# A change to a kernel

A Trainium2 kernel in Tile. Each change is traced through the code before it is run; then its result is given, and at the end why.

## The inputs

From the reference program:

~~~python
D_MODEL = 2048
BATCH = 1
SEQ = 256
DEPTH = 1
N_Q_HEADS = 32
N_KV_HEADS = 4
GROUP = N_Q_HEADS // N_KV_HEADS
HEAD_DIM = 64
ATTN_WIDTH = N_Q_HEADS * HEAD_DIM
KV_WIDTH = N_KV_HEADS * HEAD_DIM
WINDOW = 128
BLOCK = 128
NEG_INF = -1e30
N_BUCKETS = 32
MAX_DISTANCE = 128
LRU_WIDTH = D_MODEL
LRU_BLOCKS = 16
LRU_BLOCK_W = LRU_WIDTH // LRU_BLOCKS
CONV_WIDTH = 4
LRU_C = 8.0
D_FF = 4 * D_MODEL
EPS = 1e-6
IN_SPLITS = (LRU_WIDTH, LRU_WIDTH, ATTN_WIDTH, KV_WIDTH, KV_WIDTH, D_MODEL, D_MODEL)
IN_WIDTH = sum(IN_SPLITS)
DEPTH_2 = 2
HEAD_DIM_2 = 128
H_FOX = 6
H_DSA = 6
H_MEM = 4
D_FOX = H_FOX * HEAD_DIM_2
D_DSA = H_DSA * HEAD_DIM_2
D_MEMG = H_MEM * HEAD_DIM_2
D_MIX = D_FOX + D_DSA + D_MEMG
IDX_HEADS = 16
IDX_DIM = 64
INDEX_TOPK = 256
N_MEM = 256
Q_BLOCK = 128
ROPE_THETA = 10000.0
LN_EPS = 1e-5
ALPHA = (2 * DEPTH_2) ** 0.25
BETA = (8 * DEPTH_2) ** -0.25
NEG = -1e30
N_IN = sum(SPLITS)
_drawn_inputs = setup_inputs
def setup_inputs(seed=0):
    out = dict(first_inputs(seed))
    for name, value in second_inputs(seed + 1).items():
        if name != "x":
            out[name + "_2"] = value
    return out
def setup_inputs(seed=0):
    import zlib
    import numpy as np
    out = dict(_drawn_inputs(seed))
    spreads = {}
    factors = {'norm1_g': 8.0,
     'conv_b': 5.41,
     'lru_wa': 2.68,
     'lru_ba': 8.0,
     'lru_bx': 8.0,
     'attn_sinks': 8.0,
     'rel_bias': 3.42,
     'norm2_g': 5.761,
     'final_g': 2.689,
     'mem_2': 3.666,
     'b_forget_2': 40.752,
     'w_mem_kv_2': 3.523}
    for name, (base, spread) in spreads.items():
        noise = np.random.default_rng([zlib.crc32(name.encode()), seed]).standard_normal(out[name].shape)
        drawn = base * np.exp(spread * noise) if base else spread * noise
        out[name] = __import__('jax').numpy.asarray(drawn.astype(out[name].dtype))
    for name, factor in factors.items():
        out[name] = (out[name] * factor).astype(out[name].dtype)
    return out
~~~

## The kernel

This version passes the check below. Parts that the changes do not touch are left out, as marked.

~~~python
import math
from collections import deque
from contextlib import ExitStack
import numpy as np
import concourse.bass as bass
import concourse.tile as tile
from concourse import mybir
from concourse.masks import make_identity
F32 = mybir.dt.float32
F32R = mybir.dt.float32r
AF = mybir.ActivationFunctionType
OP = mybir.AluOpType
AX = mybir.AxisListType
P = 128
S = 256
D = 2048
KC = D // P
BIG = -1e30
LOW = -3e38
RAW = 3
HALF = 4
T4 = 5
SEGS = [(0, 8), (8, 16)]
MODE_A = 3
RATE = 0.5
PE_WAIT = 8
SKEW = 32
ALPHA = 4.0 ** 0.25
GELU = math.sqrt(2.0 / math.pi)
V_NAMES = ["norm1_g", "conv_w0", "conv_w1", "conv_w2", "conv_w3", "conv_b", "lru_ba", "lru_bx",
           "lru_lambda", "norm2_g", "final_g", "ln_gain0", "ln_gain1", "ln_bias0", "ln_bias1"]
V_AT = {n: 16 * i for i, n in enumerate(V_NAMES)}
V_BADA = 16 * len(V_NAMES)
V_W = V_BADA + 96
C_MASK, C_RC, C_RS, C_IC, C_IS, C_KS, C_DELTA = 0, 256, 512, 768, 1024, 1280, 1536
C_W = 1542
ORDER_2 = (["misc"] + [f"iq{i}" for i in range(8)] + [f"dq{i}" for i in range(6)]
           + [f"dk{i}" for i in range(6)] + [f"dv{i}" for i in range(6)]
           + [f"mq{i}" for i in range(4)] + [f"fq{i}" for i in range(6)]
           + [f"fk{i}" for i in range(6)] + [f"fv{i}" for i in range(6)]
           + [f"dg{i}" for i in range(6)] + [f"mg{i}" for i in range(4)]
           + [f"fg{i}" for i in range(6)])
BASE_2 = dict(fq=0, fk=768, fv=1536, fg=2304, f_logit=3072, dq=3078, dk=3846, dv=4614, dg=5382,
              iq=6150, ik=7174, iw=7238, mq=7254, mg=7766)
ORDER_1 = ([f"{a}{4 * g + i}" for g in range(4) for a in ("lx", "lg") for i in range(4)]
           + ["k0", "k1", "v0", "v1"] + [f"q{i}" for i in range(16)])
BASE_1 = dict(lx=0, lg=2048, q=4096, k=6144, v=6400, ga=6656, gb=8704)
class Unit:
    def __init__(self, src, rhs, evac, kc0=0, nk=KC, mode=2, load=None):
        self.rhs, self.evac, self.kc0, self.nk, self.mode = rhs, evac, kc0, nk, mode
        self.load = load or Load(src, nk)
        self.at = self.load.units * nk
        self.load.units += 1
        self.load.native = mode == 4
class Load:
    def __init__(self, src, nk):
        self.src, self.nk, self.units, self.raw, self.tag, self.done = src, nk, 0, None, "w", []
    @property
    def blocks(self):
        return self.units * self.nk
    @property
    def pieces(self):
        return 0 if self.native else (self.blocks + 7) // 8
class Job:
    def __init__(self, gen):
        self.gen, self.wants, self.over, self.after = gen, None, False, 0
    def step(self, now=0):
        try:
            self.wants = next(self.gen)
            self.after = now + PE_WAIT
        except StopIteration:
            self.over = True
class Net:
    def __init__(self, ctx, tc, t, out, taps=None):
        self.tc, self.nc, self.t, self.out, self.taps = tc, tc.nc, t, out, taps or {}
        pool = lambda name, **kw: ctx.enter_context(tc.tile_pool(name=name, bufs=1, **kw))
        self.sb = pool("sb")
        self.pp = pool("pp", space=bass.MemoryType.PSUM)
        self.dr = pool("dr", space=bass.MemoryType.DRAM)
        self.entries = []
        self.conc = 2
        self.n = 0
    def tile(self, shape, tag, bufs, dtype=F32):
        self.n += 1
        return self.sb.tile(shape, dtype, tag=tag, name=f"{tag}_{self.n}", bufs=bufs)
    def one(self, shape, name, dtype=F32):
        return self.sb.tile(shape, dtype, tag=name, name=name, bufs=1)
    def b32(self, shape, dtype=F32):
        return self.tile(shape, "b32", 3, dtype)
    def pair(self):
        return self.b32([P, KC, 2 * S], F32R)
    def b16(self, shape):
        return self.tile(shape, "b16", 2)
    def t4(self, shape):
        return self.tile(shape, "t4", T4)
    def t1(self):
        return self.tile([P, S], "t1", 6)
    def sm(self, w=16):
        return self.tile([P, 16], "sm", 8)[:, :w]
    def bank(self):
        self.n += 1
        return self.pp.tile([P, 512], F32, tag="sd", name=f"sd_{self.n}", bufs=5)
    def tt(self, out, a, b, op):
        self.nc.vector.tensor_tensor(out, a, b, op=op)
    def ts(self, out, a, s1, op0, s2=None, op1=None):
        if s2 is None:
            self.nc.vector.tensor_scalar(out, a, s1, None, op0=op0)
        else:
            self.nc.vector.tensor_scalar(out, a, s1, s2, op0=op0, op1=op1)
    def stt(self, out, a, s, b, op0, op1, accum=None):
        self.nc.vector.scalar_tensor_tensor(out, a, s, b, op0=op0, op1=op1, accum_out=accum)
    def act(self, out, a, func, **kw):
        self.nc.scalar.activation(out, a, func, **kw)
    def split(self, dst, src):
        n = dst.shape[-1] // 2
        hi = dst[..., :n]
        self.act(hi, src, AF.Copy)
        self.tt(dst[..., n:], src, hi.bitcast(F32), OP.subtract)
    def vec(self, name):
        return self.vecs[:, V_AT[name]:V_AT[name] + 16]
    def tap(self, name, ap):
        if name in self.taps:
            self.nc.sync.dma_start(self.taps[name], ap)
    def W(self, *a, **k):
        self.entries.append(("W", [Unit(*a, **k)]))
    def K(self, units):
        for u in units[1:]:
            u.load.tag = "t4"
        self.entries.append(("W", units))
    def G(self, col, early=False):
        self.entries.append(("G", (col, early)))
    def L(self, dst, src):
        self.entries.append(("L", (dst, src)))
    def X(self, fn, end=False):
        self.entries.append(("E" if end else "X", fn))
    def task(self, gen, first=False):
        self.tasks.insert(0 if first else len(self.tasks), Job(gen))
    def advance(self, pe, tasks=True):
        for job in self.evacs + (self.tasks[:self.conc] if tasks else []):
            if (job.wants == "pe") == pe and (not pe or self.now >= job.after):
                job.step(self.now)
        self.evacs = [j for j in self.evacs if not j.over]
        self.tasks = [j for j in self.tasks if not j.over]
    def flush(self):
        while self.evacs:
            for job in self.evacs:
                job.step()
            self.evacs = [j for j in self.evacs if not j.over]
    def drain(self, n=0):
        self.flush()
        while len(self.tasks) > n:
            for job in self.tasks[:self.conc]:
                job.step()
            self.tasks = [j for j in self.tasks if not j.over]
    def run(self):
        self.evacs, self.tasks, self.now = [], [], 0
        loads, conv = [], []
        for i, (kind, e) in enumerate(self.entries):
            if kind == "W":
                new = [u.load for u in e if u.at == 0]
                loads += new
                conv += [(i, x, p) for p in range(2) for x in new if p < x.pieces]
            elif kind in "GL":
                loads.append((kind, e))
                if kind == "G":
                    conv.append((i, e, 0))
        tiles = {}
        at = dict(load=0, conv=0, out=0, early=0, pieces=0)
        def load():
            while at["load"] < len(loads):
                e = loads[at["load"]]
                if isinstance(e, Load):
                    if at["out"] == RAW:
                        return
                    at["out"] += 1
                    e.raw = self.tile([P, D], "raw", RAW)
                    dst = e.raw[:, :e.blocks * P]
                    if e.units == 1:
                        self.nc.sync.dma_start(dst, e.src.rearrange("p k n -> p (k n)"))
                    else:
                        self.nc.sync.dma_start(dst.rearrange("p (u x) -> p u x", u=e.units),
                                               e.src.rearrange("u p k n -> p u (k n)"))
                elif e[0] == "L":
                    self.nc.sync.dma_start(e[1][0](), e[1][1])
                else:
                    col, early = e[1]
                    src = self.t["w_ada"][col]
                    if early:
                        if at["early"] == HALF - 1:
                            return
                        at["early"] += 1
                        pair = self.tile([P, 1024], "wh", HALF), self.tile([P, 1024], "wl", HALF)
                        for n, x in enumerate(pair):
                            self.nc.sync.dma_start(x, src[:, n * 1024:(n + 1) * 1024])
                        tiles[e[1]] = pair
                    else:
                        if at["out"] == RAW:
                            return
                        at["out"] += 1
                        tiles[e[1]] = self.tile([P, D], "raw", RAW)
                        self.nc.sync.dma_start(tiles[e[1]], src)
                at["load"] += 1
        def freed(what="out"):
            at[what] -= 1
            load()
        def product(e):
            col, early = e
            x = tiles.pop(e)
            dst = self.mod[:, col:col + 1]
            if early:
# ... lines 211 to 218 left out
        def convert(until, pieces):
            while at["conv"] < len(conv):
                i, e, p = conv[at["conv"]]
                if isinstance(e, tuple):
                    if i > until or e not in tiles:
                        return
                    at["conv"] += 1
                    product(e)
                    continue
                if e.raw is None:
                    return
                if e.tag == "w":
                    if at["pieces"] >= pieces:
                        return
                    at["pieces"] += 1
                    wh, wl = self.tile([P, 1024], "wh", HALF, F32R), self.tile([P, 1024], "wl", HALF, F32R)
                else:
                    wh, wl = (self.tile([P, 1024], "t4", T4, F32R) for _ in range(2))
                at["conv"] += 1
                src = e.raw[:, p * 1024:min(p * 1024 + 1024, e.blocks * P)]
                n = src.shape[-1]
                self.act(wh[:, :n], src, AF.Copy)
                self.tt(wl[:, :n], src, wh[:, :n].bitcast(F32), OP.subtract)
                e.done.append((wh, wl))
                if p == e.pieces - 1:
                    freed()
        load()
        order = [i for i, (kind, e) in enumerate(self.entries) if kind == "W"]
        later = dict(zip(order, order[2:] + [1 << 30] * 2))
        used, credit = 0, 0
        for i, (kind, e) in enumerate(self.entries):
            if kind in "XE":
                self.more = lambda: convert(i, used + HALF)
                if kind == "X":
                    self.more()
                else:
                    convert(i, 0)
                e()
                self.more()
            if kind != "W":
                continue
            u = e[0]
            end = u.at + u.nk
            need = 0 if u.mode == 4 else (end + 7) // 8 - u.at // 8
            own = 0 if u.mode == 4 else u.load.pieces - u.at // 8 if end == u.load.blocks else end // 8 - u.at // 8
            convert(i, used + need)
            self.advance(True)
            ps = self.mm(e)
            self.now += len(e) * e[0].nk
            for u in e:
                if u.mode == 4:
                    freed()
            nxt = next((k for k, _ in self.entries[i + 1:] if k in "WE"), "E")
            for n in range(2):
                credit += e[0].nk * len(e)
                self.advance(False, credit >= KC)
                credit -= KC * (credit >= KC)
                convert(later[i], used + HALF + ((own * (n + 1) + 1) // 2 if nxt == "W" else 0))
            used += own
            for u, p in zip(e, ps):
                parts = [p[:, :S]] + ([p[:, S:]] if u.mode == 2 else [])
                self.evacs.append(Job(u.evac(parts)))
        self.drain()
    def mm(self, units):
        mm = self.nc.tensor.matmul
        out = []
        for u in units:
            self.n += 1
            out.append(self.pp.tile([P, 512], F32, tag="mm", name=f"mm_{self.n}", bufs=3))
        for k in range(units[0].nk):
            for u, ps in zip(units, out):
                rhs = u.rhs()[:, u.kc0 + k]
                first, last = k == 0, k == u.nk - 1
                if u.mode == 4:
                    mm(ps[:, :S], u.load.raw[:, k * P:(k + 1) * P], rhs, start=first, stop=last)
                    continue
                at = u.at + k
                wh, wl = (x[:, at % 8 * P:at % 8 * P + P] for x in u.load.done[at // 8])
                if u.mode == 2:
                    mm(ps, wh, rhs, start=first, stop=False)
                else:
                    mm(ps[:, :S], wh, rhs[:, :S], start=first, stop=False)
                    mm(ps[:, :S], wh, rhs[:, S:], start=False, stop=False)
                mm(ps[:, :S], wl, rhs[:, :S], start=False, stop=last)
        return out
    def total(self, parts, out=None):
        if len(parts) == 1:
            if out is None:
                return parts[0]
            self.act(out, parts[0], AF.Copy)
            return out
        t = self.t1()
        self.act(t, parts[1], AF.Copy)
        yield
        out = t if out is None else out
        self.tt(out, t, parts[0], OP.add)
        return out
    def column_sums(self, accs):
        b = self.bank()
        last = len(accs[0]) - 1
        for n, acc in enumerate(accs):
            for qt in range(2):
                c = 2 * n + qt
                for m in range(last + 1):
                    self.nc.tensor.matmul(b[:, c:c + 1], acc[m][:, qt * P:(qt + 1) * P], self.ones[:, 0:1],
                                          start=m == 0, stop=m == last)
        return b
    def over_partitions(self, dst, col):
        for qt in range(2):
            self.nc.tensor.matmul(dst[:, qt * P:(qt + 1) * P], col[:, qt:qt + 1].to_broadcast([P, P]), self.ident,
                                  start=True, stop=True)
    def rsqrt(self, v, eps):
        w = self.sm(8)
        u, y, z = w[:, 0:2], w[:, 2:4], w[:, 4:6]
        self.ts(u, v, eps, OP.add)
        self.act(y, u, AF.Sqrt)
        self.nc.vector.reciprocal(y, y)
        self.tt(z, y, y, OP.mult)
        self.stt(z, u, -0.5, z, OP.mult, OP.mult)
        self.stt(y, z, 1.5, y, OP.add, OP.mult)
        return y
    def rms(self, acc):
        b = self.column_sums([acc])
        y = self.rsqrt(b[:, 0:2], 1e-6)
        r = self.bank()[:, :S]
        self.over_partitions(r, y)
        return r
    def warm_sqrt(self):
        self.act(self.zero2, self.zero, AF.Sqrt)
    def attend(self, seg, scores, bias, sink, values, done):
# ... lines 349 to 359 left out
        for j in range(2):
            for qt, keys, at in seg:
                c = 2 * j + qt
                if bias is None:
                    nc.vector.tensor_reduce(mx[:, c:c + 1], ss[j][:, at:at + keys], axis=AX.X, op=OP.max)
                else:
                    nc.vector.tensor_tensor_reduce(s[:, j, at:at + keys], ss[j][:, at:at + keys],
                                                   bias(j, qt, keys), 1.0, LOW, OP.add, OP.max,
                                                   mx[:, c:c + 1])
        if sink is None:
# ... lines 370 to 422 left out
    def start(self):
# ... lines 424 to 455 left out
        self.kvm = self.dr.tile([2, 2, P, 1024], F32, tag="kvm", name="kvm")
# ... lines 457 to 494 left out
    def chunks(self, first, affine, last):
        got = {}
        for n in range(KC + 2):
            if n < KC:
                got[n] = first(n)
            if n >= 1 and n - 1 < KC:
                affine(n - 1, got[n - 1])
            if n >= 2:
                last(n - 2, got.pop(n - 2))
    def small(self):
# ... lines 505 to 511 left out
        x, e, s, z, acc, l = (self.sm() for _ in range(6))
# ... lines 513 to 528 left out
        self.skew = self.dr.tile([32, SKEW, 384], F32, tag="skew", name="skew")
        nc.scalar.dma_start(self.skew, rows[:32, None, :384].to_broadcast([32, SKEW, 384]))
    def log1p(self, out, e, s, z, acc):
        self.ts(s, e, 2.0, OP.add)
        self.nc.vector.reciprocal(s, s)
        self.tt(s, s, e, OP.mult)
        self.tt(z, s, s, OP.mult)
        self.ts(acc, z, 1.0 / 15, OP.mult)
        for n in (13, 11, 9, 7, 5, 3):
            self.stt(acc, acc, 1.0 / n, z, OP.add, OP.mult)
        self.stt(acc, acc, 1.0, s, OP.add, OP.mult)
        self.ts(out, acc, 2.0, OP.mult)
    def to_rows(self, vt, dst, c):
        yield "pe"
        b = self.bank()
        for kt in range(2):
            self.nc.tensor.transpose(b[:, kt * P:(kt + 1) * P], vt[:, kt * P:(kt + 1) * P], self.ident)
        yield
        self.act(dst[:, :, c:c + P], b[:, :S].rearrange("p (a b) -> p a b", a=2), AF.Copy)
# ... lines 548 to 562 left out
    def split_begin(self):
        self.part = self.b32([P, 32, S])
    def part_unit(self, name, seg, first, last, load):
        kind, n = name[:2], int(name[2:])
        part = lambda: self.part[:, n + 16 * (kind == "lg")]
        def evac(parts):
            yield
            v = parts[0]
            if first:
                self.act(part(), v, AF.Copy)
            elif not last:
                self.tt(part(), part(), v, OP.add)
            else:
                yield from (self.lx_done if kind == "lx" else self.lg_done)(n, part(), v)
# ... lines 577 to 614 left out
    def lru_group(self, g):
# ... lines 616 to 618 left out
        w = [self.tile([P, 4, P], "lw", 1), self.scr[:, 7680:].rearrange("p (a b) -> p a b", a=4)]
# ... lines 620 to 622 left out
        for _ in range(3):
# ... lines 624 to 671 left out
    def k_unit(self, n):
        def evac(parts):
            yield
            if n == 0:
                kv = self.tile([P, 1542], "blk", 1)
                self.kd = kv[:, :1024].rearrange("p (a b) -> p a b", a=4)
                self.va = kv[:, 1024:1536].rearrange("p (a b) -> p a b", a=2)
            k = yield from self.total(parts)
            yield
            for j in range(2):
                for d in range(2):
                    self.act(self.kd[64 * d:64 * d + 64, 2 * n + j], k[64 * j:64 * j + 64], AF.Copy)
        return evac
    def v_unit(self, n):
        def evac(parts):
            yield
            v = yield from self.total(parts, self.t1())
            yield from self.to_rows(v, self.va, n * P)
        return evac
    def q_unit(self, n):
        def evac(parts):
            yield
            if n == 0:
                self.q = self.b16([P, KC, S])
                self.attp = None
                self.attended = []
            q = yield from self.total(parts)
            yield
            self.act(self.q[:, n], q, AF.Copy, scale=0.125)
            self.task(self.local_attention(n))
        return evac
# ... lines 703 to 713 left out
        def scores(j, qt, keys, out):
            r = slice(64 * j, 64 * j + 64)
            nc.tensor.matmul(out, self.q[r, n, qt * P:(qt + 1) * P], self.kd[r, g, :keys], start=True, stop=True)
        def values(j, o):
            return lambda kt: self.va[:, kt, 64 * g:64 * g + 64], o[64 * j:64 * j + 64, :S]
        def done(o):
            if self.attp is None:
                self.act(self.q[:, n], o[:, :S], AF.Copy)
                self.attended.append(n)
            else:
                self.split(self.attp[:, n], o[:, :S])
        yield from self.attend([(0, P, 0), (1, S, P)], scores, lambda j, qt, keys: bt[:, j, S - keys:],
                               (self.sinks[:, 2 * n:2 * n + 2], self.sinks[:, 32 + 2 * n:34 + 2 * n]), values, done)
    def block1(self):
        t = self.t
        mem = [(l, i) for l in range(2) for i in range(8)]
        gs = deque(x for kc in range(KC) for x in (16 + kc, kc))
        done = [0]
        def g(n, early=False):
            for _ in range(n):
                if gs:
                    self.G(gs.popleft(), early)
                    if len(gs) % 2 == 0:
                        kc = done[0]
                        done[0] += 1
                        self.X(lambda kc=kc: self.task(self.h_chunk(kc)))
# ... lines 740 to 752 left out
        def whole(name):
            self.W(t["w_in"][ORDER_1.index(name)], lambda: self.h, unit[name[0]](int(name[1:])), mode=3)
        rest = deque(range(32, 96))
        owed = [0.0]
        def some(rate):
            owed[0] += rate
            while owed[0] >= 1 and rest:
                owed[0] -= 1
                self.G(rest.popleft())
# ... lines 762 to 780 left out
        def ga_evac(n):
            def evac(parts):
                yield
                th = yield from self.total(parts)
                yield
                self.act(self.part[:, 16 + n], th, AF.Tanh, scale=0.5)
            return evac
        def ya_evac(n):
            def evac(parts):
                yield
                v = yield from self.total(parts)
                yield
                ya = self.part[:, 16 + n]
                self.stt(ya, ya, 1.0, v, OP.add, OP.mult)
            return evac
        def gb_evac(n):
            def evac(parts):
                yield
                th = yield from self.total(parts)
                yield
                self.act(self.part[:, n], th, AF.Tanh, scale=0.5)
            return evac
        def yb_evac(n):
            def evac(parts):
                yield
                if n == 0:
                    self.mg = self.pair()
                v = yield from self.total(parts)
                m = self.t1()
                self.stt(m, self.part[:, n], 1.0, v, OP.add, OP.mult)
                self.tt(m, m, self.part[:, 16 + n], OP.add)
                yield
                self.act(self.mg[:, n, :S], m, AF.Copy)
                yield
                self.tt(self.mg[:, n, S:], m, self.mg[:, n, :S].bitcast(F32), OP.subtract)
            return evac
        def wo_evac(n):
            def evac(parts):
                yield
                if n == 14:
                    self.warm_sqrt()
                x = self.x[:, n]
                for p in parts:
                    self.stt(x, p, self.gate1[:, n:n + 1], x, OP.mult, OP.add)
                yield from self.squares(n)
            return evac
# ... lines 827 to 829 left out
        def lru_ready():
            self.flush()
            self.lru_over = getattr(self, "lru_over", False)
            self.tap("h", self.h[:, :, :S].bitcast(F32))
            while not self.lru_over:
                for job in self.tasks[:self.conc]:
                    job.step()
                self.tasks = [j for j in self.tasks if not j.over]
# ... lines 838 to 841 left out
        def att_pair():
            self.tap("rec", self.rec[:, :, :S].bitcast(F32))
            self.attp = self.pair()
            done = list(self.attended)
            def convert():
                for n in done:
                    self.split(self.attp[:, n], self.q[:, n])
                    yield
            self.task(convert())
# ... lines 851 to 855 left out
        def att_ready():
            self.drain()
            self.x = self.b16([P, KC, S])
            self.nc.scalar.dma_start(self.x, t["xT"])
# ... lines 860 to 863 left out
        def merged_ready():
            self.flush()
            self.tap("att", self.attp[:, :, :S].bitcast(F32))
            self.tap("merged", self.mg[:, :, :S].bitcast(F32))
            self.tap("mod0", self.mod[:, :48])
            self.gate1 = self.one([P, 16], "gate1")
            self.tt(self.gate1, self.mod[:, 32:48], self.vecs[:, V_BADA + 32:V_BADA + 48], OP.add)
            self.ts(self.gate1, self.gate1, 0.5, OP.mult)
# ... lines 872 to 884 left out
            def first(kc):
                v = self.t1()
                self.tt(v, self.x[:, kc], r, OP.mult)
                return v
            def affine(kc, v):
                if kc % 3 == 2:
                    self.ts(v, v, a[:, kc:kc + 1], OP.mult, m[:, 48 + kc:49 + kc], OP.add)
                else:
                    self.act(v, v, AF.Identity, scale=a[:, kc:kc + 1], bias=m[:, 48 + kc:49 + kc])
                self.act(self.h[:, kc, :S], v, AF.Copy)
            def last(kc, v):
                self.tt(self.h[:, kc, S:], v, self.h[:, kc, :S].bitcast(F32), OP.subtract)
# ... lines 897 to 933 left out
        def ff1(c):
            units = [(t["w_ff1"][16 * c + n], h, f1_evac(c, n)) for n in range(16)]
            if c == 0:
                self.K([Unit(*u) for u in units[:2]])
                units = units[2:]
            for u in units:
                some(0.55)
                self.W(*u)
        def ff2(c):
            for n in range(16):
                self.W(t["w_ff2"][c, n], lambda: hid[c], f2_evac(c, n))
        def gate2():
            self.load_cons()
            self.gate2 = self.one([P, 16], "gate2")
            self.tt(self.gate2, self.mod[:, 80:96], self.vecs[:, V_BADA + 80:V_BADA + 96], OP.add)
            self.xs = self.b16([P, KC, S])
        ff1(0)
        ff1(1)
        while rest:
            self.G(rest.popleft())
        self.X(gate2)
        ff2(0)
# ... lines 956 to 961 left out
    def squares(self, n):
        x = self.x[:, n]
        if n == 0:
            self.act(self.r1, x, AF.Square)
            return
        q = self.t1()
        self.act(q, x, AF.Square)
        if n == 15:
            self.sq = q
            return
        yield
        self.tt(self.r1, self.r1, q, OP.add)
    def rope(self, out, v, c, s, scale=None):
        w = self.t1()
        k = {} if scale is None else dict(scale=scale)
        self.act(w[:64], v[64:], AF.Copy, **k)
        self.act(w[64:], v[:64], AF.Copy, **k)
        if scale is None:
            self.tt(out, v, c, OP.mult)
        else:
            self.stt(out, v, scale, c, OP.mult, OP.mult)
        yield
        self.tt(w, w, s, OP.mult)
        self.tt(out, out, w, OP.add)
    def load_cons(self):
        cons = self.tile([P, 1542], "blk", 1)
        self.nc.scalar.dma_start(cons, self.t["cons"])
        at = lambda c, n=S: cons[:, c:c + n]
        self.mask, self.rc, self.rs, self.ic, self.isn = (at(c) for c in (C_MASK, C_RC, C_RS, C_IC, C_IS))
        self.ks, self.delta = at(C_KS), at(C_DELTA, 6)
    def layer(self, l):
        nc, t = self.nc, self.t
        L = {}
        def begin():
            if l == 0:
# ... lines 997 to 1001 left out
                def residual():
                    for n in range(0, 16, 4):
                        yield
                        for m in range(n, n + 4):
                            self.tt(self.x[:, m], self.x[:, m], self.r1, OP.mult)
                    self.tap("xb2", self.x)
                self.task(residual())
            a, b, w = self.b32([P, 8192]), self.b32([P, 8192]), self.b16([P, 4096])
            rows = lambda x, at, n: x[:, at * S:(at + n) * S].rearrange("p (a b) -> p a b", a=n)
            L.update(dq=rows(a, 0, 6), dk=rows(a, 6, 6), kmem=rows(a, 12, 4), iq=rows(a, 16, 8),
                     fq=rows(a, 16, 6), fk=rows(a, 22, 6), mq=rows(a, 28, 4))
            two = lambda at, n: b[:, at:at + 2 * n].rearrange("p (a b) -> p a b", a=2)
            L.update(dv=two(0, 768), fv=two(1536, 768), vmem=two(3072, 512), y=rows(b, 16, 16))
            L.update(kpad=w[:, 0:512].rearrange("p (a b) -> p a b", a=2), sc=w[:, 512:896], sel=w[:, 896:1280],
                     wi=w[:, 1280:1312], cl=w[:, 1536:1792], cr=w[:, 1792:2048],
                     rel=[w[:, 2048:2560], w[:, 2560:3072]], csh=w[:, 3072:3328], s12=w[:, 3328:3840],
                     s4=w[:, 3840:4096])
            nc.scalar.dma_start(L["kmem"], self.kvm[l, 0].rearrange("p (a b) -> p a b", a=4))
            nc.scalar.dma_start(L["vmem"], self.kvm[l, 1].rearrange("p (a b) -> p a b", a=2))
# ... lines 1021 to 1025 left out
        def whole(parts, out=None, scale=None):
            if l == 0:
                v = yield from self.total(parts, self.t1())
                out = v if out is None else out
                if scale is None:
                    self.tt(out, v, self.r1, OP.mult)
                else:
                    self.stt(out, v, scale, self.r1, OP.mult, OP.mult)
                return out
            if scale is None:
                return (yield from self.total(parts, self.t1() if out is None else out))
            v = yield from self.total(parts)
            self.ts(out, v, scale, OP.mult)
            return out
        def misc_evac(parts):
            yield
            v = yield from whole(parts)
            k, w = self.t1(), self.t1()
            yield
            self.act(w[0:32], v[32:64], AF.Copy)
            self.act(w[32:64], v[0:32], AF.Copy)
            u, z = self.t1(), self.t1()
            self.act(u[0:16], v[96:112], AF.Copy, scale=0.25)
            self.act(z[0:6], v[64:70], AF.Copy)
            self.tt(k[:64], v[:64], self.ic[:64], OP.mult)
            yield
            self.tt(w[:64], w[:64], self.ks[:64], OP.mult)
            self.tt(k[:64], k[:64], w[:64], OP.add)
            self.ts(z[0:6], z[0:6], self.bfor[:, l:l + 1], OP.add)
            self.task(forget(z))
            yield "pe"
            b = self.bank()
            for qt in range(2):
                nc.tensor.transpose(b[:, 16 * qt:16 * qt + 16], u[0:16, qt * P:(qt + 1) * P], self.ident[:16, :16])
            yield
            for d in range(2):
                self.act(L["kpad"][32 * d:32 * d + 32, d], k[0:32], AF.Copy)
                self.act(L["kpad"][64 + 32 * d:96 + 32 * d, d], k[32:64], AF.Copy)
            nc.vector.tensor_copy(L["wi"], b[:, :32])
        def forget(z):
            e, r, q, acc = (self.t1()[:6] for _ in range(4))
            z = z[:6]
            yield
            self.stt(e, z, -1.0, z, OP.mult, OP.max)
            yield
            self.act(e, e, AF.Exp, scale=-1.0)
            yield
            self.log1p(r, e, r, q, acc)
            self.stt(z, z, 0.0, r, OP.min, OP.subtract)
            nc.gpsimd.memset(q, 1.0)
            yield
            nc.vector.tensor_tensor_scan(L["cl"][0:6], q, z, 0.0, OP.mult, OP.add)
            yield
            self.act(L["cr"][32:38], L["cl"][0:6], AF.Copy, scale=-1.0)
        def index():
            for i in range(8):
                yield "pe"
                bs = []
                for qt in range(2):
                    keys = (qt + 1) * P
                    b = self.bank()
                    o = b[:, :2 * keys].rearrange("p (a b) -> p a b", a=2)
                    nc.tensor.matmul(o, L["iq"][:, i, qt * P:(qt + 1) * P], L["kpad"][:, :, :keys],
                                     start=True, stop=True)
                    bs.append(b)
                yield
                for qt in range(2):
                    keys = (qt + 1) * P
                    self.act(L["rel"][qt][:, :2 * keys], bs[qt][:, :2 * keys], AF.Relu, scale=0.125)
                yield
                for qt in range(2):
                    keys, at = (qt + 1) * P, qt * P
                    for d in range(2):
                        w = L["wi"][:, 16 * qt + 2 * i + d:16 * qt + 2 * i + d + 1]
                        base = self.mask[:, S - keys:] if i == 0 and d == 0 else L["sc"][:, at:at + keys]
                        self.stt(L["sc"][:, at:at + keys], L["rel"][qt][:, d * keys:(d + 1) * keys], w, base,
                                 OP.mult, OP.add)
            for r in range(8):
                for at, keys in ((0, P), (P, S)):
                    m = self.sm(8)
                    nc.vector.max(m, L["sc"][:, at:at + keys])
                    nc.vector.match_replace(L["sc"][:, at:at + keys], m, L["sc"][:, at:at + keys], LOW)
                yield
            self.ts(L["sel"], L["sc"], LOW, OP.is_equal, 1.0, OP.subtract)
            for at, keys in ((0, P), (P, S)):
                self.stt(L["sel"][:, at:at + keys], L["sel"][:, at:at + keys], -BIG, self.mask[:, S - keys:],
# ... lines 1112 to 1114 left out
        def heads(q, k, v, h, y):
            def scores(j, qt, keys, out):
                nc.tensor.matmul(out, L[q][:, h + j, qt * P:(qt + 1) * P], L[k][:, h + j, :keys],
                                 start=True, stop=True)
            def values(j, o):
                return lambda kt: L[v][:, kt, (h + j) * P:(h + j + 1) * P], o[:, j * S:(j + 1) * S]
            def done(o):
                self.act(L["y"][:, y + h:y + h + 2], o.rearrange("p (a b) -> p a b", a=2), AF.Copy)
            return scores, values, done
        def dsa(h):
            scores, values, done = heads("dq", "dk", "dv", h, 6)
            while "indexed" not in L:
                yield
            yield from self.attend(causal, scores, lambda j, qt, keys: L["sel"][:, qt * P:qt * P + keys],
                                   None, values, done)
        def mem(h):
            scores, values, done = heads("mq", "kmem", "vmem", h, 12)
            yield from self.attend([(0, S, 0), (1, S, S)], scores, None, None, values, done)
        def fox(h):
            _, values, done = heads("fq", "fk", "fv", h, 0)
            rh = []
            for j in range(2):
                r = self.t1()
                self.ts(r, L["cr"], self.delta[:, h + j:h + j + 1], OP.mult)
                rh.append(r)
            def scores(j, qt, keys, out):
                nc.tensor.matmul(out, L["fq"][:, h + j, qt * P:(qt + 1) * P], L["fk"][:, h + j, :keys],
                                 start=True, stop=False)
                nc.tensor.matmul(out, L["cl"][:, qt * P:(qt + 1) * P], rh[j][:, :keys], start=False, stop=True)
            yield from self.attend(causal, scores, lambda j, qt, keys: self.mask[:, S - keys:], None, values, done)
        scale = P ** -0.5
        def evac(kind, n):
            def iq(parts):
                yield
                v = yield from whole(parts)
                yield
                yield from self.rope(L["iq"][:, n], v, self.ic, self.isn)
                if n == 7:
                    self.task(index())
            def dq(parts):
                yield
                v = yield from whole(parts)
                yield
                yield from self.rope(L["dq"][:, n], v, self.rc, self.rs, scale)
            def dk(parts):
                yield
                v = yield from whole(parts)
                yield
                yield from self.rope(L["dk"][:, n], v, self.rc, self.rs)
            def v(parts):
                yield
                x = yield from whole(parts)
                yield from self.to_rows(x, L[kind], n * P)
                if n == 5:
                    for h in (0, 2, 4):
                        self.task((dsa if kind == "dv" else fox)(h))
            def fk(parts):
                yield
                yield from whole(parts, L["fk"][:, n])
            def q(parts):
                yield
                yield from whole(parts, L[kind][:, n], scale)
                if kind == "mq" and n == 3:
                    self.task(mem(0))
                    self.task(mem(2))
            def gate(parts):
                yield
                at = n + dict(fg=0, dg=6, mg=12)[kind]
                g = yield from whole(parts)
                th = self.t1()
                yield
                self.act(th, g, AF.Tanh, scale=0.5)
                yield
                y = L["y"][:, at]
                self.stt(g, th, 1.0, g, OP.add, OP.mult)
                self.stt(y, g, 0.5, y, OP.mult, OP.mult)
                if kind == "fg":
                    yield
                    self.split(L["yp"][:, at], y)
            return dict(misc=misc_evac, iq=iq, dq=dq, dk=dk, dv=v, fv=v, fk=fk, fq=q, mq=q, dg=gate, mg=gate,
                        fg=gate)[kind]
        def pairs():
            for n in range(6, 16):
                self.split(L["yp"][:, n], L["y"][:, n])
                yield
        def before_fg():
            self.drain()
            L["yp"] = self.pair()
            self.task(pairs())
        units = []
        for i, name in enumerate(ORDER_2):
            kind = name.rstrip("0123456789")
            unit = (t["w_in_2"][l, i], lambda: self.xp, evac(kind, int(name[len(kind):] or 0)))
            if name == "fg0":
                self.X(before_fg)
            elif name in ("dq0", "fq0", "dg0"):
                self.X(self.flush)
            if l == 1 and i < 2:
                units.append(Unit(*unit))
                if i == 1:
                    self.K(units)
            else:
                self.W(*unit)
        def after():
            self.drain()
            self.tap(f"ycat{l}", L["y"])
        def sums(n):
            d = self.x[:, n]
            if n == 15:
                self.sq = self.t1()
                self.act(self.sq, d, AF.Square)
            elif n:
                self.tt(L["s12"][:, :S], L["s12"][:, :S], d, OP.add)
                q = self.t1()
                self.act(q, d, AF.Square)
                yield
                self.tt(L["s12"][:, S:], L["s12"][:, S:], q, OP.add)
            else:
                self.act(L["s12"][:, :S], d, AF.Copy)
                self.act(L["s12"][:, S:], d, AF.Square)
        def first_sums():
            s4, x = L["s4"], self.x
            self.tt(s4, x[:, 0], x[:, 1], OP.add)
            self.tt(s4, s4, x[:, 2], OP.add)
            self.tt(s4, s4, x[:, 3], OP.add)
            yield "pe"
            b = self.bank()
            nc.tensor.matmul(b[:, :S], self.ones, s4, start=True, stop=True)
            yield
            self.act(L["csh"], b[:, :S], AF.Copy, scale=4.0)
            for n in range(4):
                yield
                self.tt(x[:, n], x[:, n], L["csh"], OP.subtract)
                yield from sums(n)
        def o_evac(n):
            def evac(parts):
# ... lines 1251 to 1260 left out
                if n > 3:
                    while "shift" not in L:
                        yield
                    self.tt(z, z, L["csh"], OP.subtract)
                    yield
                    yield from sums(n)
# ... lines 1267 to 1270 left out
        def norm():
            self.flush()
            s1, s2 = L["s12"][:, :S], L["s12"][:, S:]
            b = self.column_sums([[s1, self.x[:, 15]], [s2, self.sq]])
            w = self.sm()
# ... lines 1276 to 1288 left out
            def first(n):
                u = self.t1()
                self.tt(u, x[:, n], mr[:, :S], OP.subtract)
                self.tt(u, u, mr[:, S:], OP.mult)
                return u
            def affine(n, u):
                self.act(self.x[:, n], u, AF.Identity, scale=gain[:, n:n + 1], bias=bias[:, n:n + 1])
                if l == 0:
                    self.act(self.xp[:, n, :S], self.x[:, n], AF.Copy)
                elif n % 4 == 3:
                    nc.sync.dma_start(self.out.rearrange("(k p) t -> p k t", p=P)[:, n - 3:n + 1],
                                      self.x[:, n - 3:n + 1])
            def last(n, u):
                if l == 0:
                    self.tt(self.xp[:, n, S:], self.x[:, n], self.xp[:, n, :S].bitcast(F32), OP.subtract)
# ... lines 1304 to 1306 left out
def body(tc, t, out, taps=None, blocks=2):
    with ExitStack() as ctx:
        net = Net(ctx, tc, t, out, taps)
        ctx.enter_context(tc.manual_schedule())
        net.start()
        net.block1()
        if blocks > 1:
            for l in range(2):
                net.layer(l)
        net.run()
def tiled(w):
    k, n = w.shape
    return np.ascontiguousarray(w.reshape(k // P, P, n // P, P).transpose(2, 1, 0, 3))
def feat(x):
    return np.ascontiguousarray(x.T.reshape(KC, P, S).transpose(1, 0, 2))
# ... lines 1322 to 1326 left out
    def table(half):
        f = (np.float32(10000.0) ** (-np.arange(half, dtype=np.float32) / np.float32(half))).astype(np.float32)
        a = pos[:, None] * f[None, :]
        return np.cos(a).T.astype(np.float32), np.sin(a).T.astype(np.float32)
# ... lines 1331 to 1340 left out
def buckets():
    rel = 255 - np.arange(384)
    ok = (rel >= 0) & (rel < 128)
    r = np.clip(rel, 0, 127)
    large = 16 + (np.log(np.maximum(r, 1).astype(np.float32) / np.float32(16)) / np.float32(math.log(8.0))
                  * np.float32(16)).astype(np.int32)
    b = np.where(r < 16, r, np.minimum(large, 31))
    hot = np.zeros((32, 768), np.float32)
    hot[b[ok], np.arange(384)[ok]] = 1.0
    hot[:, 384:] = np.where(ok, 0.0, BIG)
    return hot
# ... lines 1352 to 1354 left out
        kind = name.rstrip("0123456789")
# ... lines 1356 to 1393 left out
def kernel(**inputs):
    import concourse.bacc as bacc
    from concourse.bass_utils import run_bass_kernel_spmd
    nc = bacc.Bacc("TRN2", target_bir_lowering=False, num_devices=1, dynamic_dma_scratch_size=1024)
    arrays = {f"in_{k}": v for k, v in layout(inputs).items()}
    t = {k[3:]: nc.dram_tensor(k, v.shape, F32, kind="ExternalInput").ap() for k, v in arrays.items()}
    out = nc.dram_tensor("out", (D, S), F32, kind="ExternalOutput").ap()
    with tile.TileContext(nc) as tc:
        body(tc, t, out)
    r = run_bass_kernel_spmd(nc, [arrays], core_ids=[0])
    return np.ascontiguousarray(r.results[0]["out"].T)[None]
~~~

## The check

Each version is built for the chip and then run in the instruction-level simulator with its race detector on. The run must end, and the outputs must be finite and agree with the reference within bounds. A version can fail by a data race, a semaphore race, a deadlock, NaN or inf, wrong values, a read of memory that it has not written, or a refusal by the build. The simulator fills memory that was never written with NaN and refuses most reads of bytes that still belong to an earlier tile. Tile gives a tile its slot at its first write; tiles of one tag take their slots in the order in which the code first writes them, while other ready work may be reordered; a deadlock over slots is found when the kernel is built. The race detector takes semaphore waits and drains, with what follows from them, as order. Queue order serves between TensorE's matmuls and transposes, except in the row-tile case below; on another engine it does not order a compute instruction's write after an earlier compute instruction's read, whatever the distance. It also counts as data races, when nothing orders them, two engines on one PSUM bank and 32-partition quadrant, reads included; two matmuls from different row tiles of one tiling mode into one bank and quadrant; and two Pool instructions in which different Q7 cores both read or both write the same 16 partitions, the cores being counted from each operand's start partition. A wait on an engine's compute instruction covers its earlier compute instructions. Most reads of SBUF or PSUM bytes last written under another tensor's name are refused, padding included.

## Change 1, to the kernel above

~~~diff
--- before.py
+++ after.py
@@ -34,12 +34,10 @@
 V_W = V_BADA + 96
 C_MASK, C_RC, C_RS, C_IC, C_IS, C_KS, C_DELTA = 0, 256, 512, 768, 1024, 1280, 1536
 C_W = 1542
-ORDER_2 = (["misc"] + [f"iq{i}" for i in range(8)] + [f"dq{i}" for i in range(6)]
-           + [f"dk{i}" for i in range(6)] + [f"dv{i}" for i in range(6)]
-           + [f"mq{i}" for i in range(4)] + [f"fq{i}" for i in range(6)]
-           + [f"fk{i}" for i in range(6)] + [f"fv{i}" for i in range(6)]
-           + [f"dg{i}" for i in range(6)] + [f"mg{i}" for i in range(4)]
-           + [f"fg{i}" for i in range(6)])
+ORDER_2 = (["misc"] + [f"iq{i}" for i in range(8)] + [f"mq{i}" for i in range(4)]
+           + [f"dq{i}" for i in range(6)] + [f"dk{i}" for i in range(6)] + [f"dv{i}" for i in range(6)]
+           + [f"fq{i}" for i in range(6)] + [f"fk{i}" for i in range(6)] + [f"fv{i}" for i in range(6)]
+           + [f"dg{i}" for i in range(6)] + [f"mg{i}" for i in range(4)] + [f"fg{i}" for i in range(6)])
 BASE_2 = dict(fq=0, fk=768, fv=1536, fg=2304, f_logit=3072, dq=3078, dk=3846, dv=4614, dg=5382,
               iq=6150, ik=7174, iw=7238, mq=7254, mg=7766)
 ORDER_1 = ([f"{a}{4 * g + i}" for g in range(4) for a in ("lx", "lg") for i in range(4)]
@@ -136,7 +134,7 @@
     def task(self, gen, first=False):
         self.tasks.insert(0 if first else len(self.tasks), Job(gen))
     def advance(self, pe, tasks=True):
-        for job in self.evacs + (self.tasks[:self.conc] if tasks else []):
+        for job in self.evacs[::-1] + (self.tasks[:self.conc] if tasks else []):
             if (job.wants == "pe") == pe and (not pe or self.now >= job.after):
                 job.step(self.now)
         self.evacs = [j for j in self.evacs if not j.over]
@@ -164,7 +162,7 @@
                 loads.append((kind, e))
                 if kind == "G":
                     conv.append((i, e, 0))
-        tiles = {}
+        tiles, pending = {}, deque()
         at = dict(load=0, conv=0, out=0, early=0, pieces=0)
         def load():
             while at["load"] < len(loads):
@@ -238,8 +236,12 @@
                 src = e.raw[:, p * 1024:min(p * 1024 + 1024, e.blocks * P)]
                 n = src.shape[-1]
                 self.act(wh[:, :n], src, AF.Copy)
-                self.tt(wl[:, :n], src, wh[:, :n].bitcast(F32), OP.subtract)
                 e.done.append((wh, wl))
+                pending.append((e, p, src, wh[:, :n], wl[:, :n]))
+        def settle(n=0):
+            while len(pending) > n:
+                e, p, src, wh, wl = pending.popleft()
+                self.tt(wl, src, wh.bitcast(F32), OP.subtract)
                 if p == e.pieces - 1:
                     freed()
         load()
@@ -248,13 +250,17 @@
         used, credit = 0, 0
         for i, (kind, e) in enumerate(self.entries):
             if kind in "XE":
-                self.more = lambda: convert(i, used + HALF)
+                def more():
+                    settle()
+                    convert(i, used + HALF)
+                    settle()
+                self.more = more
                 if kind == "X":
-                    self.more()
+                    more()
                 else:
                     convert(i, 0)
                 e()
-                self.more()
+                more()
             if kind != "W":
                 continue
             u = e[0]
@@ -262,6 +268,7 @@
             need = 0 if u.mode == 4 else (end + 7) // 8 - u.at // 8
             own = 0 if u.mode == 4 else u.load.pieces - u.at // 8 if end == u.load.blocks else end // 8 - u.at // 8
             convert(i, used + need)
+            settle(max(0, at["pieces"] - used - need))
             self.advance(True)
             ps = self.mm(e)
             self.now += len(e) * e[0].nk
@@ -273,6 +280,7 @@
                 credit += e[0].nk * len(e)
                 self.advance(False, credit >= KC)
                 credit -= KC * (credit >= KC)
+                settle()
                 convert(later[i], used + HALF + ((own * (n + 1) + 1) // 2 if nxt == "W" else 0))
             used += own
             for u, p in zip(e, ps):
@@ -1044,7 +1052,7 @@
             yield
             self.act(w[0:32], v[32:64], AF.Copy)
             self.act(w[32:64], v[0:32], AF.Copy)
-            u, z = self.t1(), self.t1()
+            u, z = L["rel"][0][:, :S], L["rel"][0][:, S:]
             self.act(u[0:16], v[96:112], AF.Copy, scale=0.25)
             self.act(z[0:6], v[64:70], AF.Copy)
             self.tt(k[:64], v[:64], self.ic[:64], OP.mult)
@@ -1063,7 +1071,7 @@
                 self.act(L["kpad"][64 + 32 * d:96 + 32 * d, d], k[32:64], AF.Copy)
             nc.vector.tensor_copy(L["wi"], b[:, :32])
         def forget(z):
-            e, r, q, acc = (self.t1()[:6] for _ in range(4))
+            e, r, q, acc = (x[:6] for x in (L["s12"][:, :S], L["s12"][:, S:], L["csh"], L["s4"]))
             z = z[:6]
             yield
             self.stt(e, z, -1.0, z, OP.mult, OP.max)
@@ -1165,18 +1173,16 @@
                 yield
                 x = yield from whole(parts)
                 yield from self.to_rows(x, L[kind], n * P)
-                if n == 5:
-                    for h in (0, 2, 4):
-                        self.task((dsa if kind == "dv" else fox)(h))
+                if n % 2:
+                    self.task((dsa if kind == "dv" else fox)(n - 1))
             def fk(parts):
                 yield
                 yield from whole(parts, L["fk"][:, n])
             def q(parts):
                 yield
                 yield from whole(parts, L[kind][:, n], scale)
-                if kind == "mq" and n == 3:
-                    self.task(mem(0))
-                    self.task(mem(2))
+                if kind == "mq" and n % 2:
+                    self.task(mem(n - 1))
             def gate(parts):
                 yield
                 at = n + dict(fg=0, dg=6, mg=12)[kind]
~~~

### Trace

1. The hunks, in order:
   - `ORDER_2`: the four `mq` units move from behind `dv5` to behind `iq7`.
   - `advance`: evacuation jobs are stepped newest first.
   - `pending`: a new Python deque.
   - `convert`: emits only the ScalarE copy into `wh` (tags `wh`, `t4`). The subtract into `wl` (tags `wl`, `t4`) and `freed()` move to `settle(n)`.
   - `more`: becomes settle, convert, settle.
   - A `settle(max(0, at["pieces"] - used - need))` precedes `mm`, and a `settle()` precedes each later `convert`.
   - `misc_evac`: `u`, `z` move from tag `t1` to the halves of `L["rel"][0]` (columns 2048:2304 and 2304:2560 of `w`).
   - `forget`: four `t1` tiles become `s12` (two halves), `csh`, `s4`.
   - `v` and `q` evacuations start `dsa`, `fox`, `mem` per head pair.

2. `ORDER_2`. There are still 1+8+4+6+6+6+6+6+6+6+4+6 = 65 names. `layer` takes `t["w_in_2"][l, i]` by enumerating `ORDER_2`; `layout` and `columns_2` are left out, so their use of the list is not printed. The `name == "fg0"` and `("dq0", "fq0", "dg0")` tests go by name, and `i < 2` still covers `misc` and `iq0`.
   - Does `mq` land on live rows? `mq` is rows 28..31 of `a`, `iq` is 16..23, `kmem` is 12..15. No overlap.
   - `fq` (16..21) and `fk` (22..27) overwrite `iq`. Between `iq7` and `fq0` lie 4+18 = 22 units, as before.

3. Does `index` finish reading `iq` before `fq0` is written? Per `i` it takes one PE step and two other steps; a 16-block unit offers one `advance(True)` and two `advance(False)`. So 8 units serve the matmuls and 4 the sort passes. It is queued at `iq7`, ahead of `mem(0)`, so within the first `conc` tasks once `forget` (and `residual` in layer 0) go. Twelve fit well inside 22. `dsa` loops on `while "indexed" not in L`; `index` stands ahead of it, so it cannot be starved. That answers the overlap.

4. `settle` count: can `mm` read a `wl` not yet written? For ordinary 16-block units, at the start of unit i let `used` = U. After `mm`, n=0 converts to U+5 and n=1 settles, then converts to U+6, leaving one piece pending. At the next unit used = U+2, pieces = U+6, need = 2: the keep count is 2, and those two are pieces 5 and 6, which belong to the unit after. Pieces 3 and 4 are settled.
   - Last unit before an X or E entry: the limit before an E is only U+4, and `more()` settles all.
   - `K` entries: conversion order is w0, t0, w1, t1, then later w pieces. `at["pieces"]` counts only w. With two later w pieces the keep count is 2, exactly those behind t1. With none it is 0. A later K's uncounted t4 pieces make it settle more, never less.
   - Shared loads (`need` 1, `own` 1): `used` advances only on a finished piece, so the current piece stays outside the kept tail.

5. Can the later `freed()` starve a load, so that `convert` returns on `e.raw is None` or a G not in `tiles`, and `mm` indexes past `done`? Three raw slots exist. Conversion goes in entry order, so anything pending while unit i is still unconverted belongs to units before i, and the `settle` before each earlier `mm` has emptied those. A pending load therefore holds a slot only when it is at or behind the current unit's position. Within K, both raws are loaded before either is released. Mode 4 needs its raw only, loaded before later ones. Nothing starves.

6. Lifetime of `src` and slots. `src` is a view of `e.raw`; `at["out"]` falls only after the subtract, so the next raw tile is first written after the last read in program order. `wl` tiles are first written in deque order. For t4 the order becomes wh, wh, wl, wl at most, four tiles of five. Each subtract precedes its own matmul in emission, and reads only the raw tile and the earlier copy, so its reads make no cycle on VectorE.

7. Reversed evacuations: does a newer job read what an older one writes in the same call? Jobs are appended one unit apart, so an older job that has waited neither for the PE nor in a `while` loop is two steps ahead. `wo_evac(0)` writes `r1` in its step 2; `wo_evac(1)` adds in its step 3, a unit later. `q_unit(0)` and `yb_evac(0)` make their tiles in step 2, before the next job's step 2. `mq0` finishes (step 3) a unit before `mq1`, so `mem(0)` has both rows; `dv0` likewise ends a unit before `dv1`.
   - Only K appends two jobs together: `misc` with `iq0`, and the first two `f1_evac`. `iq0` reads nothing from `misc`. `f1_evac` is left out, so whether job 1 relies on job 0 is not shown.

8. Tag `t1`, six slots, at layer 1's K pair. In one `advance(False)`: `iq1` writes its copy t; `iq0` holds v, writes w; `misc` holds v, writes w and k. That is 6. The next first write is `iq1`'s v on VectorE, ahead of `iq0`'s releasing operations on the same engine. Would it wait for ever? `misc`'s v was last read in the preceding call (`self.tt(k[:64], v[:64], ...)` and four ScalarE copies), so one slot is free. The count holds because `u` and `z` have left the tag.

9. `u` and `z` in `rel[0]`. `index` writes `L["rel"][0][:, :2 * keys]` with keys = 128, columns 0..255 only: `u`'s half. `u` is read by the two transposes before `index` is created at `iq7`, so that is a write after read which Tile orders. `z`, columns 256..511, is never written by `index`, so `forget` may run on beside it. `z[0:6]` is written by ScalarE before `ts` reads it.

10. `forget` scratch: `s12` 3328:3840, `csh` 3072:3328, `s4` 3840:4096, rows 0..5. Each is written before read: e by `stt`, r and acc inside `log1p`, q there and then by `memset`. Later, `first_sums` overwrites `s4` and `csh`, and `sums(0)` overwrites `s12`, in full. All operands start at partition 0, so no two SBUF inputs lie in different quadrants.

11. Earlier attention. `fox(0)` reads `fv` columns of heads 0 and 1, written by `fv0` and `fv1`; all `fk` and `fq` units precede. `mem(0)` reads `kmem`, `vmem` loaded in `begin`, and writes `y` rows 12 on, clear of `vmem` (3072..4095 against 4096 up). `mem` now runs beside `index`: two `sd` banks of `index` and two score banks make four; the rest of `attend` is left out. An `index` bank is read in the very next step, so its slot returns quickly. Bank order between engines stays with Tile's tracking.

12. Weighing: no printed line yields a fault. The riskiest new access is `mm` reading a `wl` whose subtract was deferred, closed by `settle(max(0, at["pieces"] - used - need))`. What stays open is `f1_evac` under reversed stepping and slot pressure inside `attend`, where a failure would be a build refusal or a slot deadlock. The forecast is a pass.

Verdict before the run: it passes the check (chance of passing: 75 in 100).

### Result

The version passed the check.

## Why change 1 passed

A near version deadlocked:

~~~text
DeadlockException: Deadlock detected!
Tile raw_3109_21766 (needed by I-21767, InstDMACopy from kernel.py::179) is waiting for a slot of tag 'raw' of pool 'sb' (bufs=3); all of that tag's slots are held by raw_3059_21435, raw_3086_21650, raw_3098_21703.
Tile t1_3096_21700 (needed by I-21721, InstTensorTensor from kernel.py::104) is waiting for a slot of tag 't1' of pool 'sb' (bufs=6); all of that tag's slots are held by t1_3091_21658, t1_3097_21701, t1_3102_21709, t1_3103_21711, t1_3104_21717, t1_3105_21718.
[cut]
~~~

From that version to this one (the hunks that bear on the fault; 4 others are left out):

~~~diff
--- before.py
+++ after.py
@@ -1055,5 +1053,5 @@
             self.act(w[0:32], v[32:64], AF.Copy)
             self.act(w[32:64], v[0:32], AF.Copy)
-            u, z = self.t1(), self.t1()
+            u, z = L["rel"][0][:, :S], L["rel"][0][:, S:]
             self.act(u[0:16], v[96:112], AF.Copy, scale=0.25)
             self.act(z[0:6], v[64:70], AF.Copy)
~~~

The place that matters here is `misc_evac` beside `iq0` and `iq1` on tag `t1`, six slots. With evacuations stepped newest first, `iq1`'s copy and `iq0`'s rope `w` are written before `misc` writes `k`. Holding `misc`'s `v` and `w` too, that is four, and `k` makes five.

The line that keeps it right is `u, z = L["rel"][0][:, :S], L["rel"][0][:, S:]`. In the near version `u, z = self.t1(), self.t1()` were first written before `k`. The message does not name the variables, but the ids fit: t1_3096_21700 and t1_3097_21701 are likely `k, w`, and t1_3104_21717 and t1_3105_21718 likely `u, z`. The waiter I-21721 is a tensor_tensor, `self.tt(k[:64], ...)`. The other holders are likely `misc`'s `v` (3091), `iq1`'s copy (3102) and `iq0`'s rope `w` (3103).

That makes six held and `k` seventh. `v` is freed by the waiting instruction itself; the two `w` tiles, the copy and `z` by VectorE work behind it, and `u` by TensorE transposes emitted later. The raw wait likely follows, since deferred subtracts release raw tiles on that engine.

The rules, from the task: slots go at first write, and one tag's first writes keep code order. The kernel before had these `t1` lines but stepped `misc` first, so `k` was written earlier.

On a chip. No chip run of this version is shown, and a pass in the simulator leaves that open.

The trace in hindsight. The forecast was right. Step 8 decided it: it found the place and the reason, "`u` and `z` have left the tag". Its sum is false: "That is 6" counts `iq0`'s `v`, whose last reads, in `rope` before its first yield, are emitted before `misc` writes `k`. Five are live at that write. At `iq1`'s `v` four are held, so two slots are free, not "one slot is free".

Step 10's "All operands start at partition 0" is false: `forget` also writes `L["cr"][32:38]`. That is an output, so its conclusion on inputs stands.

Step 3's "So 8 units serve the matmuls" and its sum of twelve are false. `advance(True)` comes before `self.now` grows, and `PE_WAIT` is 8, so a job that asks for the PE in `advance(False)` is passed over at the next unit, and each `i` takes two units. The eight matmul steps span fifteen units, nineteen with the sort passes. By the printed lines the matmuls still end before `fq0` is evacuated, so the conclusion on `iq` stands.

The pass settles, for the check, the doubts about `f1_evac` under reversed stepping and slots inside `attend`. Steps 7 and 11 rested partly on those left-out lines.

To carry over. When interleaved jobs are stepped in a new order, recount each tag's live tiles at every first write in the new emission order, especially a tile created early but written after others of its tag.
